# A change to a kernel

A Trainium2 kernel in Tile. Each change is traced through the code before it is run; then its result is given, and at the end why.

## The inputs

From the reference program:

~~~python
D_MODEL = 1024
BATCH = 1
SEQ = 512
DEPTH = 2
N_HEADS = 16
HEAD_DIM = D_MODEL // N_HEADS
Q_BLOCK = 128
POOL_WINDOWS = (2, 4, 8, 16)
N_POOL_GROUPS = len(POOL_WINDOWS)
POOL_CH = D_MODEL // N_POOL_GROUPS
N_EXPERTS = 32
N_EXPERT_GROUPS = 4
EXPERTS_PER_GROUP = N_EXPERTS // N_EXPERT_GROUPS
TOPK_GROUPS = 1
TOP_K = 2
D_FF_EXPERT = D_MODEL // 2
EXPERT_BLOCK = 256
N_MIXERS = 2
N_ATTN = (DEPTH + 1) // 2
N_POOL = DEPTH // 2
RMS_EPS = 1e-6
kernel_name = "fox_pool_interleaved_grouped_moe_adaln"
_drawn_inputs = setup_inputs
def setup_inputs(seed: int = 0) -> dict:
    key = jax.random.key(seed)
    ks = jax.random.split(key, 20)
    D, H, E, Fd = D_MODEL, N_HEADS, N_EXPERTS, D_FF_EXPERT
    nrm = lambda k, shape, s: jax.random.normal(k, shape, jnp.float32) * s
    return {
        "x": nrm(ks[0], (BATCH, SEQ, D), 1.0),
        "c": nrm(ks[1], (BATCH, D), 1.0),
        "norm_mix_g": 1.0 + nrm(ks[2], (DEPTH, D), 0.05),
        "norm_ffn_g": 1.0 + nrm(ks[3], (DEPTH, D), 0.05),
        "ada_w": nrm(ks[4], (DEPTH, D, 6 * D), 0.5 * D ** -0.5),
        "ada_b": nrm(ks[5], (DEPTH, 6 * D), 0.01),
        "attn_w_in": nrm(ks[6], (N_ATTN, D, 3 * D + H), D ** -0.5),
        "attn_f_bias": 2.0 + nrm(ks[7], (N_ATTN, H), 0.5),
        "attn_w_o": nrm(ks[8], (N_ATTN, D, D), D ** -0.5),
        "pool_w": nrm(ks[9], (N_POOL, N_POOL_GROUPS, POOL_CH, POOL_CH), POOL_CH ** -0.5),
        "pool_scale": 0.5 + nrm(ks[10], (N_POOL, D), 0.1),
        "router_w": nrm(ks[11], (D, E), D ** -0.5),
        "router_bias": nrm(ks[12], (E,), 0.01),
        "exp_w1": nrm(ks[13], (DEPTH, E, D, Fd), D ** -0.5),
        "exp_w3": nrm(ks[14], (DEPTH, E, D, Fd), D ** -0.5),
        "exp_w2": nrm(ks[15], (DEPTH, E, Fd, D), Fd ** -0.5),
        "norm_final_g": 1.0 + nrm(ks[16], (D,), 0.05),
    }
def setup_inputs(seed=0):
    import zlib
    import numpy as np
    out = dict(_drawn_inputs(seed))
    spreads = {}
    factors = {}
    for name, (base, spread) in spreads.items():
        noise = np.random.default_rng([zlib.crc32(name.encode()), seed]).standard_normal(out[name].shape)
        drawn = base * np.exp(spread * noise) if base else spread * noise
        out[name] = __import__('jax').numpy.asarray(drawn.astype(out[name].dtype))
    for name, factor in factors.items():
        out[name] = (out[name] * factor).astype(out[name].dtype)
    return out
~~~

## The kernel

This version passes the check below. Parts that the changes do not touch are left out, as marked.

~~~python
from contextlib import ExitStack
import concourse.bass as bass
import concourse.tile as tile
from concourse import mybir
from concourse.bass import ds
from concourse.masks import make_identity
from concourse._compat import with_exitstack
F32 = mybir.dt.float32
F32R = mybir.dt.float32r
BF16 = mybir.dt.bfloat16
I32 = mybir.dt.int32
AF = mybir.ActivationFunctionType
OP = mybir.AluOpType
AX = mybir.AxisListType
ENG = mybir.EngineType
PSUM = bass.MemoryType.PSUM
NEG = -3.0e38
EPS = 1e-6
D = 1024
T = 512
NT = 4
H = 16
NE = 32
NP = NE // 2
WINDOWS = (2, 4, 8, 16)
FRONT_SLOTS = 6
MORE_SLOTS = 6
W8 = 4
def raw(src, offset, ap):
    return bass.AP(tensor=src.tensor, offset=src.offset + offset, ap=ap)
class Stream:
    def __init__(self, nc):
        self.nc = nc
        self.pools = []
        self.free = []
        self.items = []
        self.next = 0
        self.live = {}
    def add_pool(self, pool, n):
        self.pools.append(pool)
        self.free.append(n)
    def add(self, key, src):
        self.items.append((key, src))
    def pump(self):
        while self.next < len(self.items) and any(self.free):
            i = next(i for i, n in enumerate(self.free) if n)
            key, src = self.items[self.next]
            self.next += 1
            self.free[i] -= 1
            t = self.pools[i].tile([128, 2048], F32, name="w", tag="w")
            n = 1
            for s in src.shape[1:]:
                n *= s
            dst = t[:, :n]
            if len(src.shape) == 3:
                dst = dst.rearrange("p (a b) -> p a b", b=src.shape[2])
            self.nc.sync.dma_start(dst, src)
            self.live[key] = (t, i)
    def get(self, key):
        return self.live[key][0]
    def done(self, *keys):
        for key in keys:
            self.free[self.live.pop(key)[1]] += 1
        self.pump()
# ... lines 65 to 71 left out
):
    nc = tc.nc
    V, S, PE, G = nc.vector, nc.scalar, nc.tensor, nc.gpsimd
    const = ctx.enter_context(tc.tile_pool(name="const", bufs=1))
    ring = ctx.enter_context(tc.tile_pool(name="ring", bufs=FRONT_SLOTS))
    psum = ctx.enter_context(tc.tile_pool(name="psum", bufs=2, space=PSUM))
    dram = ctx.enter_context(tc.tile_pool(name="dram", bufs=1, space=bass.MemoryType.DRAM))
    def bank(tag):
        return psum.tile([128, 512], F32, name=tag, tag=tag)
    xs = const.tile([128, NT, D], F32, name="xs")
    cc = const.tile([128, 8], F32, name="cc")
# ... lines 83 to 85 left out
    def ada_item(l, ch, j):
        stream.add(("ada", l, ch, j), ada_w[l, :, 2048 * ch:2048 * ch + 2048].rearrange(
            "(p j) n -> p j n", j=8)[:, j, :])
    def in_item(name, col):
        stream.add((name,), attn_w_in[0, :, col:col + 256].rearrange("(p j) n -> p j n", j=8))
    def expert_items(l, i):
        e0 = 2 * i
        for name, w in (("w1", exp_w1), ("w3", exp_w3)):
            for a in range(2):
                for ab in range(2):
                    stream.add((name, l, i, ab, a), w[l, e0 + ab].rearrange(
                        "(p j) f -> p (j f)", j=8)[:, 2048 * a:2048 * a + 2048])
        for a in range(2):
            for ab in range(2):
                stream.add(("w2", l, i, ab, a), exp_w2[l, e0 + ab].rearrange(
                    "(p j) d -> p (j d)", j=4)[:, 2048 * a:2048 * a + 2048])
# ... lines 102 to 109 left out
    for hf in range(2):
# ... lines 111 to 120 left out
    ident = const.tile([128, 128], F32, name="ident")
    make_identity(nc, ident)
    ones_f = const.tile([128, 128], F32, name="ones_f")
    V.memset(ones_f, 1.0)
    ones_b = const.tile([128, 128], BF16, name="ones_b")
    V.memset(ones_b, 1.0)
    tri_s = const.tile([128, 128], BF16, name="tri_s")
    G.affine_select(tri_s, ones_b, pattern=[[1, 128]], compare_op=OP.is_ge, fill=0.0, base=-1,
                    channel_multiplier=-1)
    iota = const.tile([128, 128], F32, name="iota")
    G.iota(iota, pattern=[[1, 128]], base=0, channel_multiplier=0, allow_small_or_imprecise_dtypes=True)
    w8 = const.tile([128, 8], F32, name="w8")
    G.iota(w8, pattern=[[-1, 8]], base=8, channel_multiplier=0, allow_small_or_imprecise_dtypes=True)
    rw = const.tile([128, 8, NE], F32, name="rw")
    nc.scalar.dma_start(rw, router_w.rearrange("(p j) e -> p j e", j=8))
    rbias = const.tile([128, NE], F32, name="rbias")
    nc.scalar.dma_start(rbias, raw(router_bias, 0, [[0, 128], [1, NE]]))
    eps = const.tile([128, 1], F32, name="eps")
    V.memset(eps, EPS)
    modT = [const.tile([128, 6, 8], F32, name=f"modT{l}") for l in range(2)]
    rstd = const.tile([128, NT], F32, name="rstd")
    ssq = const.tile([128, NT], F32, name="ssq")
    ada_ps = {}
    def ada_piece(l, ch, j):
        if j == 0:
            ada_ps[l] = bank("c")
        ps = ada_ps[l]
# ... lines 148 to 152 left out
        if j == 7:
            row = front.tile([128, 512], F32, name="row", tag="row")
# ... lines 155 to 171 left out
    def spread(l, v, halves, scratch):
        for h in range(2):
            dg = scratch()
            V.tensor_tensor(dg, ident[:, None, :].to_broadcast([128, 4, 128]),
                            modT[l][:, v, 4 * h:4 * h + 4, None].to_broadcast([128, 4, 128]), OP.mult)
            ps = bank("t")
            PE.matmul(ps, ones_f, dg.rearrange("p j n -> p (j n)"), start=True, stop=True)
            pv = ps.rearrange("p (j n) -> p n j", j=4)
            for n, dst in enumerate(halves):
                w = 128 // len(halves)
                dv = dst.rearrange("p (n j) -> p n j", j=8)[:, :, 4 * h:4 * h + 4]
                if n % 2 == 0:
                    S.copy(dv, pv[:, w * n:w * n + w, :])
                else:
                    V.tensor_copy(dv, pv[:, w * n:w * n + w, :])
    def rms(t, junk):
        S.activation(junk, xs[:, t, :], AF.Square, accum_out=ssq[:, t:t + 1])
        S.activation(rstd[:, t:t + 1], ssq[:, t:t + 1], AF.Sqrt, bias=eps, scale=1.0 / D)
        V.reciprocal(rstd[:, t:t + 1], rstd[:, t:t + 1])
    def turned(src, dst):
        for a in range(2):
            ps = bank("t")
            for j in range(4):
                PE.transpose(ps[:, 128 * j:128 * j + 128], src[:, 4 * a + j::8], ident)
            pv = ps.rearrange("p (j t) -> p j t", j=4)
            if a:
                V.tensor_copy(dst[:, 4:8, :], pv)
            else:
                S.copy(dst[:, 0:4, :], pv)
    fstack = ExitStack()
    front = fstack.enter_context(tc.tile_pool(name="front", bufs=1))
    crep = front.tile([128, 8, 32], F32, name="crep")
    adab = front.tile([128, 2, 6, 8], F32, name="adab")
    gains = front.tile([128, 2, 3, 8], F32, name="gains")
# ... lines 206 to 210 left out
    fb = front.tile([128, H], F32, name="fb")
    nc.scalar.dma_start(fb, raw(attn_f_bias, 0, [[0, 128], [1, H]]))
    wf = front.tile([128, 8, H], F32, name="wf")
    nc.scalar.dma_start(wf, attn_w_in[0, :, 3 * D:3 * D + H].rearrange("(p j) n -> p j n", j=8))
    tri_i = front.tile([128, 128], F32, name="tri_i")
    G.affine_select(tri_i, ones_f, pattern=[[1, 128]], compare_op=OP.is_ge, fill=0.0, base=0,
                    channel_multiplier=-1)
    cmask = front.tile([128, 128], F32, name="cmask")
# ... lines 219 to 221 left out
    def f4(shape):
        return front.tile([128] + shape, F32, name="f4", tag="f4", bufs=6)
    S.activation(cc, cc, AF.Silu)
    V.tensor_copy(crep, cc[:, :, None].to_broadcast([128, 8, 32]))
    raw_hT = front.tile([128, 8, T], F32, name="oT", tag="oT")
# ... lines 227 to 233 left out
    hThi = front.tile([128, 8, T], F32R, name="hThi", tag="hi")
    hTlo = front.tile([128, 8, T], F32R, name="hTlo", tag="lo")
# ... lines 236 to 240 left out
    fl = front.tile([128, NT, H], F32, name="fl")
    fa = front.tile([128, NT, H], F32, name="fa")
# ... lines 243 to 250 left out
    S.activation(fa, fa, AF.Exp, scale=-1.0)
    S.activation(fa, fa, AF.Ln, bias=1.0)
    V.scalar_tensor_tensor(fl, fl, 0.0, fa, op0=OP.min, op1=OP.subtract)
    Fq = front.tile([128, NT, H], F32, name="Fq")
# ... lines 255 to 263 left out
    FT = f4([T])[:H]
    S.activation(FT, psT[:H, :], AF.Copy, scale=-1.0)
    Fd = dram.tile([H, T], F32, name="Fd")
    nc.scalar.dma_start(Fd, FT)
    def split(shape, tag):
        hi = front.tile([128] + shape, F32R, name=tag + "h", tag="W8", bufs=W8)
        lo = front.tile([128] + shape, F32R, name=tag + "l", tag="W8", bufs=W8)
        return hi, lo
    def three(ps, lh, rh, first, last):
        (ah, al), (bh, bl) = lh, rh
        for n, (a, b) in enumerate(((ah, bh), (al, bh), (ah, bl))):
            PE.matmul(ps, a, b, start=first and n == 0, stop=last and n == 2)
    oT = front.tile([128, 8, T], F32, name="oT", tag="oT")
    QK = {}
    def project(hp):
        g2, hq = divmod(hp, 2)
        if hq == 0:
# ... lines 281 to 285 left out
            vs = front.tile([128, NT, 256], F32, name="vs", tag="vs", bufs=2)
# ... lines 287 to 296 left out
        hi, lo = split([2, 8, 128], "wqk")
# ... lines 298 to 303 left out
        for n, nm in enumerate("qk"):
# ... lines 305 to 307 left out
            ph = front.tile([128, T], F32R, name=nm + "h", tag=nm + "h", bufs=2)
            pl = front.tile([128, T], F32R, name=nm + "l", tag=nm + "l", bufs=2)
# ... lines 310 to 313 left out
    def attend(hp):
        vs = QK["v", hp // 2]
        hq = hp % 2
        (qh, ql), (kh, kl) = QK["q", hp], QK["k", hp]
# ... lines 318 to 320 left out
        for qt in range(NT):
# ... lines 322 to 332 left out
            mx = front.tile([128, 2], F32, name="mx", bufs=2)
            V.tensor_reduce(mx, sb[:, :, :n], AX.X, OP.max, negate=True)
            ls = front.tile([128, 2], F32, name="ls", bufs=2)
# ... lines 336 to 359 left out
    oThi = front.tile([128, 8, T], F32R, name="oThi", tag="hi")
    oTlo = front.tile([128, 8, T], F32R, name="oTlo", tag="lo")
# ... lines 362 to 366 left out
    for hf in range(2):
        wo = []
        for a in range(2):
            w = stream.get(("wo", hf, a)).rearrange("p (j n) -> p j n", j=4)
            hi, lo = split([4, 512], "wo")
            S.copy(hi, w)
            V.tensor_sub(lo, w, hi.bitcast(F32))
            stream.done(("wo", hf, a))
            wo.append((hi, lo))
        for t in range(NT):
            ps = bank("h")
            hs = slice(512 * hf, 512 * hf + 512)
            ts = slice(128 * t, 128 * t + 128)
            for j in range(8):
                hi, lo = wo[j // 4]
                three(ps, (oThi[:, j, ts], oTlo[:, j, ts]), (hi[:, j % 4, :], lo[:, j % 4, :]), j == 0, j == 7)
            tmp = f4([512])
            V.tensor_mul(tmp, ps, vecG[:, hs])
            G.tensor_add(xs[:, t, hs], xs[:, t, hs], tmp)
    fstack.close()
    if MORE_SLOTS:
        ring2 = ctx.enter_context(tc.tile_pool(name="ring2", bufs=MORE_SLOTS))
        stream.add_pool(ring2, MORE_SLOTS)
    mt = ctx.enter_context(tc.tile_pool(name="mt", bufs=1))
    stream.pump()
    def b4():
        return mt.tile([128, D], F32, name="b4", tag="b4", bufs=2)
    def u2(tag, bufs, shape, dt=F32):
        return mt.tile([128] + shape, dt, name=tag, tag=tag, bufs=bufs)
    def xgT():
        return mt.tile([128, 8, 128], F32, name="xgT", tag="xgT", bufs=2)
    rwA = mt.tile([128, 8, NE], F32, name="rwA")
    def route(l):
        gt = mt.tile([128, D], F32, name="gt", tag="gt")
        spread(l, 5, [gt], lambda: u2("s", 1, [4, 128]))
        A, sh = modT[l][:, 4, :], modT[l][:, 3, :]
        V.tensor_tensor(rwA, rw, A[:, :, None].to_broadcast([128, 8, NE]), OP.mult)
        shr = xgT()
        V.tensor_copy(shr, sh[:, :, None].to_broadcast([128, 8, 128]))
        psl = bank("c")
        for j in range(8):
            PE.matmul(psl[:, :NE], shr[:, j, :], rw[:, j, :], start=j == 0, stop=j == 7)
        cst = mt.tile([128, NE], F32, name="cst", tag="cst")
        V.tensor_copy(cst, psl[:, :NE])
        hi = mt.tile([128, NT, D], F32R, name="hi", tag="hi")
        lo = mt.tile([128, NT, D], F32R, name="lo", tag="lo")
        psl = bank("c")
        lg = mt.tile([128, NT, NE], F32, name="lg", tag="lg")
        for t in range(NT):
            rms(t, b4())
            xT = xgT()
            turned(xs[:, t, :], xT)
            S.activation(hi[:, t, :], xs[:, t, :], AF.Copy, scale=rstd[:, t:t + 1])
            V.scalar_tensor_tensor(lo[:, t, :], xs[:, t, :], rstd[:, t:t + 1], hi[:, t, :].bitcast(F32),
                                   op0=OP.mult, op1=OP.subtract)
            for j in range(8):
                PE.matmul(psl[:, NE * t:NE * t + NE], xT[:, j, :], rwA[:, j, :], start=j == 0, stop=j == 7)
            V.scalar_tensor_tensor(lg[:, t, :], psl[:, NE * t:NE * t + NE], rstd[:, t:t + 1], cst,
                                   op0=OP.mult, op1=OP.add)
        def sm(name, shape, dt=F32):
            return mt.tile(shape, dt, name=name, tag=name)
        sc = sm("sc", [128, NT, NE])
        se = sm("se", [128, 16, 8])
        e1 = sm("e1", [128, 16, 8])
        e2 = sm("e2", [128, 16, 8])
        m1 = sm("m1", [128, 16])
        m2 = sm("m2", [128, 16])
        mw = sm("mw", [128, 16])
        mg = sm("mg", [128, 4])
        S.activation(sc, lg, AF.Sigmoid)
        V.tensor_tensor(se.rearrange("p (t g) e -> p t (g e)", g=4), sc,
                        rbias[:, None, :].to_broadcast([128, NT, NE]), OP.add)
        w8b = w8[:, None, :].to_broadcast([128, 16, 8])
        def first_max(src, n, best, hot, wide, weight):
            V.tensor_reduce(best, src, AX.X, OP.max)
            bb = best[:, :, None].to_broadcast(wide)
            V.tensor_tensor(hot, src, bb, OP.is_equal)
            V.tensor_tensor(hot, hot, weight, OP.mult)
            mx = mw[:, :wide[1]]
            V.tensor_reduce(mx, hot, AX.X, OP.max)
            V.tensor_tensor(hot, hot, mx[:, :, None].to_broadcast(wide), OP.is_equal)
        first_max(se, 8, m1, e1, [128, 16, 8], w8b)
        V.scalar_tensor_tensor(se, e1, NEG, se, op0=OP.mult, op1=OP.add)
        first_max(se, 8, m2, e2, [128, 16, 8], w8b)
        V.tensor_add(e1, e1, e2)
        V.tensor_add(m1, m1, m2)
        m14 = m1.rearrange("p (t g) -> p t g", g=4)
        g4 = m2.rearrange("p (t g) -> p t g", g=4)
        first_max(m14, 4, mg, g4, [128, 4, 4], w8[:, None, :4].to_broadcast([128, 4, 4]))
        M = sm("M", [128, NT, NE], BF16)
        Mv = M.rearrange("p t (g e) -> p (t g) e", e=8)
        V.tensor_tensor(Mv, e1, m2[:, :, None].to_broadcast([128, 16, 8]), OP.mult)
        gate = sm("gate", [128, NT, NE])
        den = sm("den", [128, NT])
        V.tensor_tensor(gate, sc, M, OP.mult)
        V.tensor_reduce(den, gate, AX.X, OP.add)
        V.reciprocal(den, den)
        V.tensor_tensor(gate, gate, den[:, :, None].to_broadcast([128, NT, NE]), OP.mult)
        psr = bank("c")
        for t in range(NT):
            for u in range(t + 1):
                PE.matmul(psr[:, NE * t:NE * t + NE], tri_s if u == t else ones_b, M[:, u, :],
                          start=u == 0, stop=u == t)
        for u in range(NT):
            PE.matmul(psr[:, NE * NT:NE * NT + NE], ones_b, M[:, u, :], start=u == 0, stop=u == NT - 1)
        rank = sm("rank", [128, NT, NE])
        V.scalar_tensor_tensor(rank, psr[:, :NE * NT].rearrange("p (t e) -> p t e", e=NE), 1024.0, M,
                               op0=OP.add, op1=OP.mult)
        V.tensor_scalar(rank, rank, 1024.0, None, op0=OP.subtract)
        cnt = sm("cnt", [128, NP + 1])
        cnti = sm("cnti", [128, NP + 1], I32)
        V.tensor_reduce(cnt[:, :NP], psr[:, NE * NT:NE * NT + NE].rearrange("p (i a) -> p i a", a=2),
                        AX.X, OP.max)
        V.tensor_reduce(cnt[:, NP:], cnt[:, :NP], AX.X, OP.max)
        V.tensor_copy(cnti, cnt)
        return dict(l=l, gt=gt, hi=hi, lo=lo, gate=gate, rank=rank, cnt=cnti)
    def gather(R, rank, gate, io):
        P = u2("P", 1, [NT, 2, 64], F32R)
        wide = [128, NT, 2, 64]
        V.tensor_tensor(P, io[:, None, None, :].to_broadcast(wide), rank[:, :, :, None].to_broadcast(wide),
                        OP.is_equal)
        Pg = u2("Pg", 1, [NT, 2, 64])
        V.tensor_tensor(Pg, P.bitcast(F32), gate[:, :, :, None].to_broadcast(wide), OP.mult)
        pc = [bank("c"), bank("c")]
        for t in range(NT):
            lh = P[:, t].rearrange("p a s -> p (a s)")
            for part in ("hi", "lo"):
                for hf in range(2):
                    PE.matmul(pc[hf], lh, R[part][:, t, 512 * hf:512 * hf + 512],
                              start=t == 0 and part == "hi", stop=t == 3 and part == "lo")
        xg = b4().rearrange("s (j p) -> s j p", j=8)
        S.copy(xg[:, :, :64], pc[0].rearrange("s (p j) -> s j p", j=8))
        V.tensor_copy(xg[:, :, 64:], pc[1].rearrange("s (p j) -> s j p", j=8))
        return dict(P=P, Pg=Pg, xg=xg)
    def modulated(R, X):
        xT = xgT()
        A, sh = modT[R["l"]][:, 4, :], modT[R["l"]][:, 3, :]
        for a in range(2):
            ps = bank("t")
            for j in range(4):
                PE.transpose(ps[:, 128 * j:128 * j + 128], X["xg"][:, 4 * a + j, :], ident)
            for k in range(4):
                j = 4 * a + k
                src = ps[:, 128 * k:128 * k + 128]
                if a:
                    V.tensor_scalar(xT[:, j, :], src, A[:, j:j + 1], sh[:, j:j + 1], op0=OP.mult, op1=OP.add)
                else:
                    S.activation(xT[:, j, :], src, AF.Identity, scale=A[:, j:j + 1], bias=sh[:, j:j + 1])
        X["xT"] = xT
    def slots(X):
        P, Pg = X["P"], X["Pg"]
        pt = bank("t")
        for t in range(NT):
            PE.transpose(pt[:, 128 * t:128 * t + 128], P[:, t].rearrange("p a s -> p (a s)").bitcast(F32), ident)
        PT = u2("PT", 3, [NT, 128], F32R)
        S.copy(PT, pt.rearrange("s (t k) -> s t k", t=NT))
        pg = bank("t")
        for t in range(NT):
            PE.matmul(pg[:, 0:1], Pg[:, t].rearrange("p a s -> p (a s)"), ones_f[:, 0:1],
                      start=t == 0, stop=t == 3)
        gs = mt.tile([128, 1], F32, name="gs", tag="gs", bufs=4)
        V.tensor_copy(gs, pg[:, 0:1])
        X["PT"], X["gs"] = PT, gs
    def up(X, wt):
        p1, p3 = bank("h"), bank("h")
        for name, ps in (("w1", p1), ("w3", p3)):
            for j in range(8):
                for ab in range(2):
                    r = slice(64 * ab, 64 * ab + 64)
                    PE.matmul(ps[r, :], X["xT"][:, j, r], wt(name, ab, j), start=j == 0, stop=j == 7)
        s = mt.tile([128, 512], F32, name="s", tag="s")
        S.activation(s, p1, AF.Silu)
        g = u2("g", 2, [4, 128])
        V.tensor_tensor(g, s.rearrange("s (p j) -> s j p", j=4), p3.rearrange("s (p j) -> s j p", j=4), OP.mult)
        X["g"] = g
    def turn(X):
        ps = bank("t")
        for j in range(4):
            PE.transpose(ps[:, 128 * j:128 * j + 128], X["g"][:, j, :], ident)
        gT = u2("gT", 2, [4, 128])
        V.tensor_copy(gT, ps.rearrange("p (j t) -> p j t", j=4))
        X["gT"] = gT
    def down(R, X, wt):
        yh = mt.tile([128, D], F32R, name="yh", tag="yh")
        yl = mt.tile([128, D], F32R, name="yl", tag="yl")
        for hf in range(2):
            hs = slice(512 * hf, 512 * hf + 512)
            py = bank("y")
            for j in range(4):
                for ab in range(2):
                    r = slice(64 * ab, 64 * ab + 64)
                    PE.matmul(py[r, :], X["gT"][:, j, r], wt("w2", ab, j)[:, hs], start=j == 0, stop=j == 3)
            y = u2("y", 1, [512])
            V.scalar_tensor_tensor(y, py, X["gs"], R["gt"][:, hs], op0=OP.mult, op1=OP.mult)
            S.copy(yh[:, hs], y)
            V.tensor_sub(yl[:, hs], y, yh[:, hs].bitcast(F32))
        X["y"] = (yh, yl)
    def combine(X):
        yh, yl = X["y"]
        for hf in range(2):
            for t in range(NT):
                hs = slice(512 * hf, 512 * hf + 512)
                ps = bank("c")
                PE.matmul(ps, X["PT"][:, t, :], yh[:, hs], start=True, stop=False)
                PE.matmul(ps, X["PT"][:, t, :], yl[:, hs], start=False, stop=True)
                V.tensor_add(xs[:, t, hs], xs[:, t, hs], ps)
    BUSY = [ENG.PE, ENG.DVE, ENG.Activation]
    def experts(R):
        l = R["l"]
        def wt(i):
            def get(name, ab, j):
                if name == "w2":
                    return stream.get((name, l, i, ab, j // 2))[:, 1024 * (j % 2):1024 * (j % 2) + 1024]
                return stream.get((name, l, i, ab, j // 4))[:, 512 * (j % 4):512 * (j % 4) + 512]
            return get
        def sl(a, i):
            return a[:, :, 2 * i:2 * i + 2]
        def pick(i):
            return gather(R, sl(R["rank"], i), sl(R["gate"], i), iota[:, :64])
        def prepare(Z):
            modulated(R, Z)
            slots(Z)
        X = pick(0)
        prepare(X)
        for i in range(NP):
            up(X, wt(i))
            v = nc.values_load(R["cnt"][0:1, i:i + 1], min_val=0, max_val=T, engines=BUSY)
            with tc.If(v > 64):
                Z = gather(R, sl(R["rank"], i), sl(R["gate"], i), iota[:, 64:])
                prepare(Z)
                up(Z, wt(i))
                turn(Z)
            stream.done(*[(n, l, i, ab, a) for n in ("w1", "w3") for a in range(2) for ab in range(2)])
            last = i + 1 == NP
            Xn = None if last else pick(i + 1)
            turn(X)
            if not last:
                modulated(R, Xn)
            down(R, X, wt(i))
            if not last:
                slots(Xn)
            combine(X)
            with tc.If(v > 64):
                down(R, Z, wt(i))
                combine(Z)
            stream.done(*[("w2", l, i, ab, a) for a in range(2) for ab in range(2)])
            X = Xn
        top = nc.values_load(R["cnt"][0:1, NP:NP + 1], min_val=0, max_val=T,
                             engines=BUSY + [ENG.Pool, ENG.SP])
        with tc.If(top > 128):
            with tc.For_i(0, NP, 1) as p:
                v = nc.values_load(R["cnt"][0:1, ds(p, 1)], min_val=0, max_val=T, engines=BUSY + [ENG.Pool, ENG.SP])
                with tc.If(v > 128):
                    rk = mt.tile([128, NT, 2], F32, name="rk", tag="rk")
                    gk = mt.tile([128, NT, 2], F32, name="gk", tag="gk")
                    V.tensor_scalar(rk, R["rank"][:, :, ds(p * 2, 2)], 128.0, None, op0=OP.subtract)
                    V.tensor_copy(gk, R["gate"][:, :, ds(p * 2, 2)])
                    with tc.For_i(0, 6, 1):
                        def fetch(name, ab, j):
                            if name == "w2":
                                w = mt.tile([128, 1024], F32, name="b4", tag="b4", bufs=2)
                                src = exp_w2[l, ds(p * 2 + ab, 1)].rearrange(
                                    "o (p j) d -> p (o j) d", j=4)[:, j, :]
                                G.dma_start(w, src)
                                return w
                            w = mt.tile([128, 1024], F32, name="b4", tag="b4", bufs=2)
                            src = (exp_w1 if name == "w1" else exp_w3)[l, ds(p * 2 + ab, 1)].rearrange(
                                "o (p j) f -> p (o j) f", j=8)[:, j, :]
                            G.dma_start(w[:, :512], src)
                            return w[:, :512]
                        Z = gather(R, rk, gk, iota[:, :64])
                        prepare(Z)
                        up(Z, fetch)
                        turn(Z)
                        down(R, Z, fetch)
                        combine(Z)
                        V.tensor_scalar(rk, rk, 64.0, None, op0=OP.subtract)
    experts(route(0))
    Bm = [u2("PT", 3, [4, 128]), u2("PT", 3, [4, 128])]
    Bs = u2("PT", 3, [4, 128])
    den1 = mt.tile([128, 128], F32, name="den1", tag="den1")
    for g, win in enumerate(WINDOWS):
        b = Bm[0][:, g, :]
        G.affine_select(b, ones_f, pattern=[[1, 128]], compare_op=OP.is_ge, fill=0.0, base=0,
                        channel_multiplier=-1)
        G.affine_select(b, b, pattern=[[-1, 128]], compare_op=OP.is_ge, fill=0.0, base=win - 1,
                        channel_multiplier=1)
        V.tensor_scalar(den1, iota, 1.0, float(win), op0=OP.add, op1=OP.min)
        V.reciprocal(den1, den1)
        V.tensor_mul(Bm[1][:, g, :], b, den1)
        V.scalar_tensor_tensor(b, b, 1.0 / win, ident, op0=OP.mult, op1=OP.subtract)
        V.tensor_sub(Bm[1][:, g, :], Bm[1][:, g, :], ident)
        V.memset(Bs[:, g, :], 1.0 / win)
        G.affine_select(Bs[:, g, :], Bs[:, g, :], pattern=[[-1, 128]], compare_op=OP.is_ge, fill=0.0,
                        base=win - 1 - 128, channel_multiplier=1)
    A = [u2("g", 2, [512]) for _ in range(2)]
    sh = [u2("gT", 2, [512]) for _ in range(2)]
    gm = mt.tile([128, D], F32, name="gt", tag="gt")
    for v, dst in ((1, A), (0, sh), (2, [gm])):
        spread(1, v, dst, lambda: u2("s", 1, [4, 128]))
    pw = stream.get(("pw",))
    prev = None
    for t in range(NT):
        tag = ("yh", "yl")[t % 2]
        h = mt.tile([128, D], F32, name=tag, tag=tag)
        tmp = b4()
        rms(t, tmp)
        for k in range(2):
            ks = slice(512 * k, 512 * k + 512)
            V.scalar_tensor_tensor(h[:, ks], xs[:, t, ks], rstd[:, t:t + 1], A[k], op0=OP.mult, op1=OP.mult)
            V.tensor_add(h[:, ks], h[:, ks], sh[k])
        pT = xgT()
        for a in range(2):
            ps = bank("t")
            for k in range(4):
                cidx = 4 * a + k
                g = cidx // 2
                cs = slice(128 * cidx, 128 * cidx + 128)
                PE.matmul(ps[:, 128 * k:128 * k + 128], h[:, cs], Bm[1 if t == 0 else 0][:, g, :],
                          start=True, stop=t == 0)
                if t:
                    PE.matmul(ps[:, 128 * k:128 * k + 128], prev[96:128, cs], Bs[96:128, g, :],
                              start=False, stop=True)
            pv = ps.rearrange("p (j t) -> p j t", j=4)
            if a:
                V.tensor_copy(pT[:, 4:8, :], pv)
            else:
                S.copy(pT[:, 0:4, :], pv)
        for hf in range(2):
            ps = bank("h")
            hs = slice(512 * hf, 512 * hf + 512)
            for g in range(2):
                for k in range(2):
                    gi = 2 * hf + g
                    PE.matmul(ps[:, 256 * g:256 * g + 256], pT[:, 2 * gi + k, :],
                              pw[:, 512 * gi + 256 * k:512 * gi + 256 * k + 256], start=k == 0, stop=k == 1)
            V.tensor_mul(tmp[:, hs], ps, gm[:, hs])
            V.tensor_add(xs[:, t, hs], xs[:, t, hs], tmp[:, hs])
        prev = h
    stream.done(("pw",))
    experts(route(1))
    fg = xgT().rearrange("p j t -> p (j t)")
    G.dma_start(fg, raw(norm_final_g, 0, [[0, 128], [1, D]]))
    for t in range(NT):
        o = b4()
        rms(t, o)
        V.scalar_tensor_tensor(o, xs[:, t, :], rstd[:, t:t + 1], fg, op0=OP.mult, op1=OP.mult)
        nc.sync.dma_start(out[0, 128 * t:128 * t + 128, :], o)
_INS = ['x', 'c', 'norm_mix_g', 'norm_ffn_g', 'ada_w', 'ada_b', 'attn_w_in', 'attn_f_bias', 'attn_w_o',
        'pool_w', 'pool_scale', 'router_w', 'router_bias', 'exp_w1', 'exp_w3', 'exp_w2', 'norm_final_g']
def kernel(**inputs):
    import numpy as np
    import concourse.bacc as bacc
    from concourse.bass_utils import run_bass_kernel_spmd
    nc = bacc.Bacc("TRN2", target_bir_lowering=False, num_devices=1)
    arrays, args = {}, []
    for name in _INS:
        a = np.ascontiguousarray(inputs[name])
        arrays[f"in_{name}_dram"] = a
        args.append(nc.dram_tensor(f"in_{name}_dram", a.shape, mybir.dt.from_np(a.dtype),
                                   kind="ExternalInput").ap())
    args.append(nc.dram_tensor("out_0_dram", (1, T, D), F32, kind="ExternalOutput").ap())
    with tile.TileContext(nc) as tc:
        kernel_body(tc, *args)
    r = run_bass_kernel_spmd(nc, [arrays], core_ids=[0])
    return r.results[0]["out_0_dram"]
~~~

## The check

Each version is built for the chip and then run in the instruction-level simulator with its race detector on. The run must end, and the outputs must be finite and agree with the reference within bounds. A version can fail by a data race, a semaphore race, a deadlock, NaN or inf, wrong values, a read of memory that it has not written, or a refusal by the build. The simulator fills memory that was never written with NaN and refuses most reads of bytes that still belong to an earlier tile. Tile gives a tile its slot at its first write; tiles of one tag take their slots in the order in which the code first writes them, while other ready work may be reordered; a deadlock over slots is found when the kernel is built.

## Change 1, to the kernel above

~~~diff
--- before.py
+++ after.py
@@ -24,7 +24,7 @@
 NP = NE // 2
 WINDOWS = (2, 4, 8, 16)
 FRONT_SLOTS = 6
-MORE_SLOTS = 6
+MORE_SLOTS = 7
 W8 = 4
 def raw(src, offset, ap):
     return bass.AP(tensor=src.tensor, offset=src.offset + offset, ap=ap)
@@ -389,8 +389,6 @@
         stream.add_pool(ring2, MORE_SLOTS)
     mt = ctx.enter_context(tc.tile_pool(name="mt", bufs=1))
     stream.pump()
-    def b4():
-        return mt.tile([128, D], F32, name="b4", tag="b4", bufs=2)
     def u2(tag, bufs, shape, dt=F32):
         return mt.tile([128] + shape, dt, name=tag, tag=tag, bufs=bufs)
     def xgT():
@@ -408,16 +406,17 @@
             PE.matmul(psl[:, :NE], shr[:, j, :], rw[:, j, :], start=j == 0, stop=j == 7)
         cst = mt.tile([128, NE], F32, name="cst", tag="cst")
         V.tensor_copy(cst, psl[:, :NE])
-        hi = mt.tile([128, NT, D], F32R, name="hi", tag="hi")
-        lo = mt.tile([128, NT, D], F32R, name="lo", tag="lo")
+        hi = mt.tile([128, NT, 8, 128], F32R, name="hi", tag="hi")
+        lo = mt.tile([128, NT, 8, 128], F32R, name="lo", tag="lo")
         psl = bank("c")
         lg = mt.tile([128, NT, NE], F32, name="lg", tag="lg")
         for t in range(NT):
-            rms(t, b4())
+            rms(t, u2("y", 1, [D], BF16))
             xT = xgT()
             turned(xs[:, t, :], xT)
-            S.activation(hi[:, t, :], xs[:, t, :], AF.Copy, scale=rstd[:, t:t + 1])
-            V.scalar_tensor_tensor(lo[:, t, :], xs[:, t, :], rstd[:, t:t + 1], hi[:, t, :].bitcast(F32),
+            xv = xs[:, t, :].rearrange("s (p j) -> s j p", j=8)
+            S.activation(hi[:, t], xv, AF.Copy, scale=rstd[:, t:t + 1])
+            V.scalar_tensor_tensor(lo[:, t], xv, rstd[:, t:t + 1], hi[:, t].bitcast(F32),
                                    op0=OP.mult, op1=OP.subtract)
             for j in range(8):
                 PE.matmul(psl[:, NE * t:NE * t + NE], xT[:, j, :], rwA[:, j, :], start=j == 0, stop=j == 7)
@@ -462,6 +461,9 @@
         V.tensor_reduce(den, gate, AX.X, OP.add)
         V.reciprocal(den, den)
         V.tensor_tensor(gate, gate, den[:, :, None].to_broadcast([128, NT, NE]), OP.mult)
+        ghl = sm("ghl", [128, NT, NE, 2], F32R)
+        V.tensor_copy(ghl[:, :, :, 0], gate)
+        V.tensor_sub(ghl[:, :, :, 1], gate, ghl[:, :, :, 0].bitcast(F32))
         psr = bank("c")
         for t in range(NT):
             for u in range(t + 1):
@@ -473,60 +475,110 @@
         V.scalar_tensor_tensor(rank, psr[:, :NE * NT].rearrange("p (t e) -> p t e", e=NE), 1024.0, M,
                                op0=OP.add, op1=OP.mult)
         V.tensor_scalar(rank, rank, 1024.0, None, op0=OP.subtract)
-        cnt = sm("cnt", [128, NP + 1])
-        cnti = sm("cnti", [128, NP + 1], I32)
-        V.tensor_reduce(cnt[:, :NP], psr[:, NE * NT:NE * NT + NE].rearrange("p (i a) -> p i a", a=2),
-                        AX.X, OP.max)
-        V.tensor_reduce(cnt[:, NP:], cnt[:, :NP], AX.X, OP.max)
+        cnt = sm("cnt", [128, NE + NP + 1])
+        cnti = sm("cnti", [128, NE + NP + 1], I32)
+        V.tensor_copy(cnt[:, :NE], psr[:, NE * NT:NE * NT + NE])
+        V.tensor_reduce(cnt[:, NE:NE + NP], cnt[:, :NE].rearrange("p (i a) -> p i a", a=2), AX.X, OP.max)
+        V.tensor_reduce(cnt[:, NE + NP:], cnt[:, :NE], AX.X, OP.max)
         V.tensor_copy(cnti, cnt)
-        return dict(l=l, gt=gt, hi=hi, lo=lo, gate=gate, rank=rank, cnt=cnti)
-    def gather(R, rank, gate, io):
+        return dict(l=l, gt=gt, hi=hi, lo=lo, ghl=ghl, rank=rank, cnt=cnti)
+    def shifted(R, ps, xT, j):
+        A, sh = modT[R["l"]][:, 4, j:j + 1], modT[R["l"]][:, 3, j:j + 1]
+        if j % 2:
+            V.tensor_scalar(xT[:, j, :], ps, A, sh, op0=OP.mult, op1=OP.add)
+        else:
+            S.activation(xT[:, j, :], ps, AF.Identity, scale=A, bias=sh)
+    def gather(R, rank, ghl, io):
         P = u2("P", 1, [NT, 2, 64], F32R)
         wide = [128, NT, 2, 64]
         V.tensor_tensor(P, io[:, None, None, :].to_broadcast(wide), rank[:, :, :, None].to_broadcast(wide),
                         OP.is_equal)
-        Pg = u2("Pg", 1, [NT, 2, 64])
-        V.tensor_tensor(Pg, P.bitcast(F32), gate[:, :, :, None].to_broadcast(wide), OP.mult)
-        pc = [bank("c"), bank("c")]
-        for t in range(NT):
-            lh = P[:, t].rearrange("p a s -> p (a s)")
-            for part in ("hi", "lo"):
-                for hf in range(2):
-                    PE.matmul(pc[hf], lh, R[part][:, t, 512 * hf:512 * hf + 512],
-                              start=t == 0 and part == "hi", stop=t == 3 and part == "lo")
-        xg = b4().rearrange("s (j p) -> s j p", j=8)
-        S.copy(xg[:, :, :64], pc[0].rearrange("s (p j) -> s j p", j=8))
-        V.tensor_copy(xg[:, :, 64:], pc[1].rearrange("s (p j) -> s j p", j=8))
-        return dict(P=P, Pg=Pg, xg=xg)
-    def modulated(R, X):
+        P = P.rearrange("p t a s -> p t (a s)")
         xT = xgT()
-        A, sh = modT[R["l"]][:, 4, :], modT[R["l"]][:, 3, :]
         for a in range(2):
-            ps = bank("t")
-            for j in range(4):
-                PE.transpose(ps[:, 128 * j:128 * j + 128], X["xg"][:, 4 * a + j, :], ident)
+            ps = bank("c")
             for k in range(4):
-                j = 4 * a + k
-                src = ps[:, 128 * k:128 * k + 128]
-                if a:
-                    V.tensor_scalar(xT[:, j, :], src, A[:, j:j + 1], sh[:, j:j + 1], op0=OP.mult, op1=OP.add)
-                else:
-                    S.activation(xT[:, j, :], src, AF.Identity, scale=A[:, j:j + 1], bias=sh[:, j:j + 1])
-        X["xT"] = xT
+                pk = ps[:, 128 * k:128 * k + 128]
+                for t in range(NT):
+                    PE.matmul(pk, R["hi"][:, t, 4 * a + k, :], P[:, t], start=t == 0, stop=False)
+                    PE.matmul(pk, R["lo"][:, t, 4 * a + k, :], P[:, t], start=False, stop=t == 3)
+                shifted(R, pk, xT, 4 * a + k)
+        return dict(P=P, xT=xT, ghl=ghl)
     def slots(X):
-        P, Pg = X["P"], X["Pg"]
+        P = X["P"]
         pt = bank("t")
         for t in range(NT):
-            PE.transpose(pt[:, 128 * t:128 * t + 128], P[:, t].rearrange("p a s -> p (a s)").bitcast(F32), ident)
-        PT = u2("PT", 3, [NT, 128], F32R)
+            PE.transpose(pt[:, 128 * t:128 * t + 128], P[:, t].bitcast(F32), ident)
+        PT = u2("PT", 4, [NT, 128], F32R)
         S.copy(PT, pt.rearrange("s (t k) -> s t k", t=NT))
         pg = bank("t")
+        n = X["ghl"].shape[2]
         for t in range(NT):
-            PE.matmul(pg[:, 0:1], Pg[:, t].rearrange("p a s -> p (a s)"), ones_f[:, 0:1],
-                      start=t == 0, stop=t == 3)
+            PE.matmul(pg[:, :n], P[:, t], X["ghl"][:, t, :], start=t == 0, stop=t == 3)
         gs = mt.tile([128, 1], F32, name="gs", tag="gs", bufs=4)
-        V.tensor_copy(gs, pg[:, 0:1])
+        if n == 2:
+            V.tensor_reduce(gs, pg[:, :2], AX.X, OP.add)
+        else:
+            V.tensor_reduce(gs[:64], pg[:64, :2], AX.X, OP.add)
+            V.tensor_reduce(gs[64:], pg[64:, 2:4], AX.X, OP.add)
         X["PT"], X["gs"] = PT, gs
+    def gather1(R, rank, ghl):
+        P = u2("P", 1, [NT, 2, 64], F32R)
+        wide = [128, NT, 2, 64]
+        V.tensor_tensor(P, iota[:, None, None, 64:].to_broadcast(wide),
+                        rank[:, :, None, None].to_broadcast(wide), OP.is_equal)
+        P = P.rearrange("p t a s -> p t (a s)")
+        xT = xgT()[:, :, :64]
+        ps = bank("c")
+        for j in range(8):
+            pk = ps[:, 64 * j:64 * j + 64]
+            for t in range(NT):
+                PE.matmul(pk, R["hi"][:, t, j, :], P[:, t, :64], start=t == 0, stop=False)
+                PE.matmul(pk, R["lo"][:, t, j, :], P[:, t, :64], start=False, stop=t == 3)
+            shifted(R, pk, xT, j)
+        return dict(P=P, xT=xT, ghl=ghl)
+    def up1(X, wt, ab):
+        ps = bank("h")
+        for n, name in enumerate(("w1", "w3")):
+            for j in range(8):
+                w = wt(name, ab, j).rearrange("p (f q) -> p f q", q=4)
+                for qh in range(2):
+                    PE.matmul(ps[64 * qh:64 * qh + 64, 256 * n:256 * n + 256], X["xT"][:, j, :],
+                              w[:, :, 2 * qh:2 * qh + 2], start=j == 0, stop=j == 7)
+        s = u2("s", 1, [256])
+        S.activation(s, ps[:, :256], AF.Silu)
+        g = u2("gz", 2, [2, 128])
+        V.tensor_tensor(g, s.rearrange("s (p q) -> s q p", q=2),
+                        ps[:, 256:].rearrange("s (p q) -> s q p", q=2), OP.mult)
+        pt = bank("t")
+        for q in range(2):
+            PE.transpose(pt[:, 128 * q:128 * q + 128], g[:, q, :], ident)
+        gT = mt.tile([128, 2, 2, 64], F32, name="gTz", tag="gTz", bufs=2)
+        V.tensor_copy(gT, pt[:, :256].rearrange("p (q h s) -> p h q s", q=2, h=2))
+        X["gT"] = gT.rearrange("p h q s -> p (h q) s")
+    def down1(R, X, wt, ab):
+        yh = mt.tile([128, 512], F32R, name="yh", tag="yh")
+        yl = mt.tile([128, 512], F32R, name="yl", tag="yl")
+        py = bank("y")
+        for j in range(4):
+            for hf in range(2):
+                PE.matmul(py[64 * hf:64 * hf + 64, :], X["gT"][:, j, :],
+                          wt("w2", ab, j)[:, 512 * hf:512 * hf + 512], start=j == 0, stop=j == 3)
+        y = u2("y", 1, [512])
+        for hf in range(2):
+            r = slice(64 * hf, 64 * hf + 64)
+            V.scalar_tensor_tensor(y[r, :], py[r, :], X["gs"][r, :], R["gt"][r, 512 * hf:512 * hf + 512],
+                                   op0=OP.mult, op1=OP.mult)
+        S.copy(yh, y)
+        V.tensor_sub(yl, y, yh.bitcast(F32))
+        for hf in range(2):
+            r = slice(64 * hf, 64 * hf + 64)
+            hs = slice(512 * hf, 512 * hf + 512)
+            for t in range(NT):
+                ps = bank("c")
+                PE.matmul(ps, X["PT"][r, t, :], yh[r, :], start=True, stop=False)
+                PE.matmul(ps, X["PT"][r, t, :], yl[r, :], start=False, stop=True)
+                V.tensor_add(xs[:, t, hs], xs[:, t, hs], ps)
     def up(X, wt):
         p1, p3 = bank("h"), bank("h")
         for name, ps in (("w1", p1), ("w3", p3)):
@@ -579,71 +631,72 @@
                     return stream.get((name, l, i, ab, j // 2))[:, 1024 * (j % 2):1024 * (j % 2) + 1024]
                 return stream.get((name, l, i, ab, j // 4))[:, 512 * (j % 4):512 * (j % 4) + 512]
             return get
-        def sl(a, i):
-            return a[:, :, 2 * i:2 * i + 2]
+        ghl4 = R["ghl"].rearrange("p t e k -> p t (e k)")
         def pick(i):
-            return gather(R, sl(R["rank"], i), sl(R["gate"], i), iota[:, :64])
-        def prepare(Z):
-            modulated(R, Z)
-            slots(Z)
+            return gather(R, R["rank"][:, :, 2 * i:2 * i + 2], ghl4[:, :, 4 * i:4 * i + 4], iota[:, :64])
+        def count(k):
+            return nc.values_load(R["cnt"][0:1, k:k + 1], min_val=0, max_val=T, engines=BUSY)
         X = pick(0)
-        prepare(X)
+        slots(X)
         for i in range(NP):
             up(X, wt(i))
-            v = nc.values_load(R["cnt"][0:1, i:i + 1], min_val=0, max_val=T, engines=BUSY)
+            Z = [None, None]
+            v = count(NE + i)
             with tc.If(v > 64):
-                Z = gather(R, sl(R["rank"], i), sl(R["gate"], i), iota[:, 64:])
-                prepare(Z)
-                up(Z, wt(i))
-                turn(Z)
+                for ab in range(2):
+                    e = 2 * i + ab
+                    u = count(e)
+                    with tc.If(u > 64):
+                        Z[ab] = gather1(R, R["rank"][:, :, e], R["ghl"][:, :, e, :])
+                        slots(Z[ab])
+                        up1(Z[ab], wt(i), ab)
             stream.done(*[(n, l, i, ab, a) for n in ("w1", "w3") for a in range(2) for ab in range(2)])
             last = i + 1 == NP
             Xn = None if last else pick(i + 1)
             turn(X)
-            if not last:
-                modulated(R, Xn)
             down(R, X, wt(i))
             if not last:
                 slots(Xn)
             combine(X)
             with tc.If(v > 64):
-                down(R, Z, wt(i))
-                combine(Z)
+                for ab in range(2):
+                    u = count(2 * i + ab)
+                    with tc.If(u > 64):
+                        down1(R, Z[ab], wt(i), ab)
             stream.done(*[("w2", l, i, ab, a) for a in range(2) for ab in range(2)])
             X = Xn
-        top = nc.values_load(R["cnt"][0:1, NP:NP + 1], min_val=0, max_val=T,
+        top = nc.values_load(R["cnt"][0:1, NE + NP:NE + NP + 1], min_val=0, max_val=T,
                              engines=BUSY + [ENG.Pool, ENG.SP])
         with tc.If(top > 128):
             with tc.For_i(0, NP, 1) as p:
-                v = nc.values_load(R["cnt"][0:1, ds(p, 1)], min_val=0, max_val=T, engines=BUSY + [ENG.Pool, ENG.SP])
+                v = nc.values_load(R["cnt"][0:1, ds(p + NE, 1)], min_val=0, max_val=T, engines=BUSY + [ENG.Pool, ENG.SP])
                 with tc.If(v > 128):
                     rk = mt.tile([128, NT, 2], F32, name="rk", tag="rk")
-                    gk = mt.tile([128, NT, 2], F32, name="gk", tag="gk")
+                    gk = mt.tile([128, NT, 4], F32R, name="gk", tag="gk")
                     V.tensor_scalar(rk, R["rank"][:, :, ds(p * 2, 2)], 128.0, None, op0=OP.subtract)
-                    V.tensor_copy(gk, R["gate"][:, :, ds(p * 2, 2)])
+                    V.tensor_copy(gk, ghl4[:, :, ds(p * 4, 4)].bitcast(F32))
                     with tc.For_i(0, 6, 1):
                         def fetch(name, ab, j):
+                            w = xgT().rearrange("p j t -> p (j t)")
                             if name == "w2":
-                                w = mt.tile([128, 1024], F32, name="b4", tag="b4", bufs=2)
                                 src = exp_w2[l, ds(p * 2 + ab, 1)].rearrange(
                                     "o (p j) d -> p (o j) d", j=4)[:, j, :]
                                 G.dma_start(w, src)
                                 return w
-                            w = mt.tile([128, 1024], F32, name="b4", tag="b4", bufs=2)
                             src = (exp_w1 if name == "w1" else exp_w3)[l, ds(p * 2 + ab, 1)].rearrange(
                                 "o (p j) f -> p (o j) f", j=8)[:, j, :]
                             G.dma_start(w[:, :512], src)
                             return w[:, :512]
                         Z = gather(R, rk, gk, iota[:, :64])
-                        prepare(Z)
+                        slots(Z)
                         up(Z, fetch)
                         turn(Z)
                         down(R, Z, fetch)
                         combine(Z)
                         V.tensor_scalar(rk, rk, 64.0, None, op0=OP.subtract)
     experts(route(0))
-    Bm = [u2("PT", 3, [4, 128]), u2("PT", 3, [4, 128])]
-    Bs = u2("PT", 3, [4, 128])
+    Bm = [u2("PT", 4, [4, 128]), u2("PT", 4, [4, 128])]
+    Bs = u2("PT", 4, [4, 128])
     den1 = mt.tile([128, 128], F32, name="den1", tag="den1")
     for g, win in enumerate(WINDOWS):
         b = Bm[0][:, g, :]
@@ -669,8 +722,7 @@
     for t in range(NT):
         tag = ("yh", "yl")[t % 2]
         h = mt.tile([128, D], F32, name=tag, tag=tag)
-        tmp = b4()
-        rms(t, tmp)
+        rms(t, u2("y", 1, [D], BF16))
         for k in range(2):
             ks = slice(512 * k, 512 * k + 512)
             V.scalar_tensor_tensor(h[:, ks], xs[:, t, ks], rstd[:, t:t + 1], A[k], op0=OP.mult, op1=OP.mult)
@@ -700,15 +752,17 @@
                     gi = 2 * hf + g
                     PE.matmul(ps[:, 256 * g:256 * g + 256], pT[:, 2 * gi + k, :],
                               pw[:, 512 * gi + 256 * k:512 * gi + 256 * k + 256], start=k == 0, stop=k == 1)
-            V.tensor_mul(tmp[:, hs], ps, gm[:, hs])
-            V.tensor_add(xs[:, t, hs], xs[:, t, hs], tmp[:, hs])
+            tmp = u2("P", 1, [512])
+            V.tensor_mul(tmp, ps, gm[:, hs])
+            V.tensor_add(xs[:, t, hs], xs[:, t, hs], tmp)
         prev = h
     stream.done(("pw",))
     experts(route(1))
     fg = xgT().rearrange("p j t -> p (j t)")
     G.dma_start(fg, raw(norm_final_g, 0, [[0, 128], [1, D]]))
+    os = mt.tile([128, NT, D], F32, name="os", tag="hi")
     for t in range(NT):
-        o = b4()
+        o = os[:, t, :]
         rms(t, o)
         V.scalar_tensor_tensor(o, xs[:, t, :], rstd[:, t:t + 1], fg, op0=OP.mult, op1=OP.mult)
         nc.sync.dma_start(out[0, 128 * t:128 * t + 128, :], o)
~~~

### Trace

1. Inventory, in diff order.
   - `MORE_SLOTS` 6→7: `ring2`, tag "w", one more slot of 2048 fp32.
   - Tag "b4" goes (two slots of 4096 B).
   - `route`: `hi`/`lo` become `[NT, 8, 128]`, same bytes; the junk of `rms` goes to tag "y" in BF16; new `ghl` `[NT, NE, 2]` F32R; `cnt`/`cnti` grow to 49 columns.
   - `shifted` is new. `gather` builds xT directly in two banks "c". `modulated` and tag "Pg" go.
   - `slots`: "PT" 3→4 slots, gate sum from `ghl`.
   - New `gather1`, `up1`, `down1`: tags "gz", "gTz" (2 each), banks c, h, t, y.
   - `experts`: nested Ifs per expert; `fetch` on tag "xgT"; `gk` four wide.
   - Pool mixer: `tmp` on tag "P". Final: `os` on tag "hi".

2. `hi`/`lo` layout. `xv = xs[:, t, :].rearrange("s (p j) -> s j p", j=8)` gives channel p*8+j at [j, p]. In `gather`, `R["hi"][:, t, 4*a+k, :]` is stationary (tokens × 128 p) and `P[:, t]` moving (tokens × 128 slots), so the output is [p, slot] for j=4a+k. This matches the weights' "(p j)" layout. `A[:, j]` is per partition p, as the old `modulated` had it. Values agree.

3. Do the accumulation groups disturb each other? In `gather`, k=0 runs eight matmuls over columns 0:128, first with start and last with stop; only then does k=1 start. The Trainium skill's PSUM page says a `first_mm` clears bits and not data, and column block 0 is finished by then. `shifted` reads block 0 while PE would write block 1 of the same bank; Tile serializes same-bank pairs within a tensor, so no conflict follows. `gather1` has the same order at width 64.

4. `slots`. For the pair, `ghl4[:, :, 4*i:4*i+4]` is (e0 hi, e0 lo, e1 hi, e1 lo). Rows 0:64 are slots of e0 and sum columns 0:2; rows 64:128 sum 2:4. For one expert `shape[2]` is 2, and P carries the same 64 slots twice through the broadcast over `a`, so all 128 rows sum 0:2. All of `gs` is written.

5. `up1`. Rows 64*qh hold q = 2qh, 2qh+1, with f = 4p+q. `w[:, :, 2*qh:2*qh+2]` is 128×2 = 256 columns and fits `256*n:256*n+256`. The two qh groups are interleaved over j, but lie in quadrants 0-1 and 2-3, so their starts are independent. n=1 starts after n=0 has finished. Transposed, `pt` has columns (q, h, s); the copy to (h, q, s) makes index 2h+q, which is j of `w2`'s "(p j)". Correct.

6. `down1`. `py[64*hf...]` takes the 512-column half hf; `y`, `gs` and `gt` use the same rows r, with `gt` equal on every partition. `PT[r, t, :]` and `yh[r, :]` start on the same partition, 0 or 64, with K=64. Each `ps` comes from `bank("c")` afresh, so no PSUM tile mixes row tiles. `yh` `[512]` sits in the 4096-byte tag. Sound.

7. Could slots deadlock? "PT": at trip i, X, Z[0], Z[1] and Xn are live together: four, against bufs=4. "gs": X's is last read in `down`, before `slots(Xn)`, so three in code order, against bufs=4. "gTz": Z[0] and Z[1] against 2. "P" with one slot: each P is last read by its `slots`, and X's `slots` precedes `gather1`, which precedes `pick(i + 1)`. "xgT": X's is last read in `up`, each Z's in `up1`, before Xn's. At i=15 there is no Xn.

8. `fetch` on "xgT": Z's xT holds one slot and the weight tile the other, each weight tile being read once before the next fetch. In `down`, xT is no longer read. No cycle.

9. Remaining names. Counts: `count(e)` reads columns 0..31, `NE + i` 32..47, `NE + NP` 48; all are written before `V.tensor_copy(cnti, cnt)`. The "y" junk is 1024 BF16 = 2048 B, equal to the tag. `tmp` in "P" is 2048 B. `os` in "hi" is 16384 B and is written after the last gather's reads. `os`, `rk` and `gk` are written before they are read.

10. Space, since growth is large: +8192 (ring2), +2048 (PT), +1024 (ghl), +4096 (gz, gTz), about +256 (cnt, cnti), +32 (gk), against −8192 (b4) and −2048 (Pg): about +5.3 KiB. Total per partition in bytes, with small tiles rounded up to 32:
   - const: xs 16384, ident/ones_f/iota 1536, ones_b/tri_s 512, rw 1024, rbias 128, modT 384, cc and w8 64, eps/rstd/ssq 96 = 20128.
   - ring + ring2: 13 × 8192 = 106496.
   - mt, large: gt 4096, s 2048, xgT 8192, hi and lo 32768, P 2048, PT 8192, g 4096, gT 4096, gz 2048, gTz 2048, yh 4096, yl 4096, y 2048 = 79872.
   - mt, small: rwA 1024, cst 128, lg/sc/se/e1/e2 2560, m1/m2/mw/mg 224, M 256, gate 512, den 32, ghl 1024, rank 512, cnt and cnti 448, gs 128, rk and gk 96, den1 512 = 7456.
   - mt: 87328. Sum: 213952.

11. Against the limit. The Trainium skill's SBUF page gives 224 KiB active less 16 KiB of descriptor scratch, about 208 KiB usable = 212992. The sum is 960 over. Without the rounding (60 B in const, about 200 B in mt) it is about 213690, still 700 over. The same sum for the version before is 208544, about 4.4 KiB under, so the method fits a passing build.

12. Could anything in the sum not be live? `front` is closed by `fstack.close()` before `ring2` and `mt` are opened and is not counted. const and ring are entered on `ctx` and stay. "b4" and "Pg" have no user left and are not counted. Unseen lines 83 to 85 and others could only add to const. Each tag takes bufs times its largest tile, so nothing in `mt` overlaps.

13. Weighing. The dataflow, slot rotation and PSUM groups hold wherever printed lines show them. The one fault is the space sum: the seventh `ring2` slot spends what "b4" returned, and PT, ghl, gz and gTz overrun the remaining margin. It would be met at build, before any instruction runs. The doubt is the exact usable size, stated only as about 208 KiB, with an overrun below 1 KiB. The forecast is a refusal for lack of SBUF space when `mt` is placed.

Verdict before the run: the build refuses it (chance of passing: 22 in 100).

### Result

The version was refused by the build.

~~~text
ValueError: Not enough space for pool "mt" with 85.28125 kb per partition, max_allocated=0 in MemoryType.SB. There was 84.1875 kb per partition left
  Pool allocated at kernel.py:390
  line 784, in kernel: kernel_body(tc, *args)
~~~

## Trying a fix

Steps 10 and 11 found this fault. The 85.28125 kb that the message asks for pool "mt" is step 10's 87328 bytes; 84.1875 kb left is 86208, so 1120 are missing. Tag "gz" holds 2048 for a short-lived tile, which can share the idle slot of "y".

~~~diff
--- before.py
+++ after.py
@@ -548,5 +548,5 @@
         s = u2("s", 1, [256])
         S.activation(s, ps[:, :256], AF.Silu)
-        g = u2("gz", 2, [2, 128])
+        g = u2("y", 1, [2, 128])
         V.tensor_tensor(g, s.rearrange("s (p q) -> s q p", q=2),
                         ps[:, 256:].rearrange("s (p q) -> s q p", q=2), OP.mult)
~~~

Removing tag "gz" takes 2048 bytes from "mt", leaving 85280 against 86208, so 928 remain. The 1024-byte g fits the 2048-byte slot of "y". Its last readers are the transposes in up1, before the next up1 or down writes y, so one slot gives no cycle. All slots of ring2 stay. The remaining risk is a fault in code that the refusal kept from running, such as nested Ifs, the dynamic slice of ghl4 or narrow F32R matmuls. Chance of passing: 80 in 100.

The patched version passed the check.

The pass confirms that `mt` now fits and that the slot order builds without a deadlock; the patched version was not run on a chip. The patch cures the shortage and keeps the change's seventh `ring2` slot. The price is an added wait: a `g` in `up1` must wait for the earlier readers of "y", the previous expert's transposes included. The pass does not show which count branches the inputs took.

## Why change 1 failed

All SBUF pools open at one time must fit in one partition, each tag taking bufs times its largest tile. The size table of the Trainium skill's SBUF page gives the limit of about 208 KiB, and the build enforces the exact room left. Before the change the pools needed 5408 B less, so about 4288 B stayed free; that margin, and nothing in the order of the code, protected these lines.

On a chip. The build refuses this version, so no program exists and nothing reaches a chip.

The trace in hindsight. The forecast was right. Steps 10 and 11 decided it.

Step 11's "960 over" is false: the overrun is 1120 B. Step 13's "overrun below 1 KiB" falls with it, since 1120 B exceeds 1024 B. The 160 B difference lies in the usable size or in the left-out lines, which step 12 had named as able to add to `const`; the message does not say which. Step 11's "about 4.4 KiB under" gives 4448 B, which is 4.34 KiB, and with those 160 B it is 4288 B.

The refusal alone left the slot rotation of steps 7 and 8 unchecked. The patched version built without a deadlock over slots, with the tile of "gz" moved to "y", so that rotation held in the build.

To carry over. When a change adds or enlarges tiles or slots, add up in bytes every SBUF pool open at the same time, with bufs times the largest tile of each tag and each tile's size rounded up to a multiple of 32 B. Compare the sum with the roughly 208 KiB usable, and treat left-out allocations as able only to shrink the margin.
